# A change to a kernel

A Trainium2 kernel in raw Bass. Each change is traced through the code before it is run; then its result is given, and at the end why.

## The inputs

From the reference program:

~~~python
D_MODEL = 1024
BATCH = 1
SEQ = 512
DEPTH = 1
DEC_BATCH = 8
DEC_SEQ = 8
PAST_LEN = 1024
PAGE_SIZE = 128
HEAD_DIM = 64
ATTN_HEADS = 8
DILATED_GROUPS = ((128, 1), (512, 4), (2048, 16))
N_GROUPS = 3
ATTN_WIDTH = ATTN_HEADS * HEAD_DIM
RWKV_HEADS = 8
RWKV_WIDTH = RWKV_HEADS * HEAD_DIM
DECAY_LORA = 64
ICLR_LORA = 64
GATE_LORA = 128
D_FF = 2816
Q_BLOCK = 128
RMS_EPS = 1e-6
LN_X_EPS = 64e-5
ATTN_COLS = N_GROUPS * 3 * ATTN_WIDTH
SHIFT_SPLITS = (RWKV_WIDTH, 2 * RWKV_WIDTH, 3 * RWKV_WIDTH, 3 * RWKV_WIDTH + DECAY_LORA, 3 * RWKV_WIDTH + DECAY_LORA + ICLR_LORA)
SHIFT_COLS = 3 * RWKV_WIDTH + DECAY_LORA + ICLR_LORA + GATE_LORA
GATE_COLS = 2 * D_MODEL
IN_COLS = ATTN_COLS + SHIFT_COLS + GATE_COLS
kernel_name = 'hybrid_dilated_rwkv7_decoder_step'
~~~

The reference program's inputs, by name, type and shape:

~~~text
x_prompt: float32 [1, 512, 1024]
x_sample: float32 [8, 8, 1024]
cache_kv_w128: float32 [1, 8, 128, 2, 8, 64]
cache_kv_w512: float32 [1, 8, 512, 2, 8, 64]
cache_kv_w2048: float32 [1, 8, 1024, 2, 8, 64]
state_wkv: float32 [1, 8, 8, 64, 64]
state_shift: float32 [1, 8, 1792]
ffn1_norm: float32 [1, 1024]
ffn1_w_gate: float32 [1, 1024, 2816]
ffn1_w_up: float32 [1, 1024, 2816]
ffn1_w_down: float32 [1, 2816, 1024]
mix_norm: float32 [1, 1024]
w_in: float32 [1, 1024, 8448]
attn_q_norm: float32 [1, 3, 64]
attn_k_norm: float32 [1, 3, 64]
rwkv_mu: float32 [1, 1792]
rwkv_w0: float32 [1, 512]
rwkv_w_lora_up: float32 [1, 64, 512]
rwkv_a0: float32 [1, 512]
rwkv_a_lora_up: float32 [1, 64, 512]
rwkv_g_lora_up: float32 [1, 128, 512]
rwkv_k_k: float32 [1, 512]
rwkv_k_a: float32 [1, 512]
rwkv_r_k: float32 [1, 8, 64]
rwkv_ln_gain: float32 [1, 512]
rwkv_ln_bias: float32 [1, 512]
w_branch_attn: float32 [1, 512, 1024]
w_branch_rwkv: float32 [1, 512, 1024]
w_out: float32 [1, 1024, 1024]
ffn2_norm: float32 [1, 1024]
ffn2_w_gate: float32 [1, 1024, 2816]
ffn2_w_up: float32 [1, 1024, 2816]
ffn2_w_down: float32 [1, 2816, 1024]
~~~

## The kernel

This version passes the check below. Parts that the changes do not touch are left out, as marked.

~~~python
from contextlib import ExitStack
import numpy as np
import concourse.bass as bass
from concourse import mybir
F32 = mybir.dt.float32
F32R = mybir.dt.float32r
ALU = mybir.AluOpType
ACT = mybir.ActivationFunctionType
AX = mybir.AxisListType
D, FF = 1024, 2816
SEQ, DB, DS = 512, 8, 8
NS = DB * DS
NT = SEQ + NS
# ... lines 14 to 17 left out
CT = 4
DH = 64
# ... lines 20 to 24 left out
CH = 64
NCH = SEQ // CH
# ... lines 27 to 36 left out
                  ("lng", 4), ("lnb", 4), ("qg", 3), ("kg", 3), ("slp", 8), ("sls", 4), ("eps", 3)):
    COLS[_name] = _n
    _n += _w
NPAR = _n
KCOL = {}
# ... lines 42 to 48 stand in the diff
CFIRST = 3 * 128
XL = KD // 2
PIECE = (15, 18, 16)
# ... lines 52 to 58 stand in the diff
    c = np.zeros((128, NCONST), np.float32)
    def put(name, a):
        o, w = KCOL[name]
        c[:a.shape[0], o:o + w] = a
    r = np.arange(128)
    t, s = r[:, None], r[None, :]
    put("ident", np.eye(128))
    put("ones", np.ones((128, 128)))
    put("bones", (t // 64 == s // 64))
    for b in (2, 4, 8, 16, 32, 64):
        m = (t // b == s // b) & (t % b >= b // 2) & (s % b < b // 2)
# ... lines 70 to 75 stand in the diff
    put("SU8", (t // DS == s // DS) & (t < s))
    put("IU8", (t // DS == s // DS) & (t <= s))
    put("seq", (np.arange(64)[:, None] // DS == np.arange(8)[None, :]))
    reset = np.ones(NT)
    reset[0:SEQ:CH] = 0
    reset[SEQ::DS] = 0
    put("reset", np.broadcast_to(reset, (128, NT)))
# ... lines 83 to 96 left out
    row = np.arange(128)
# ... lines 98 to 110 left out
class Own:
    def __init__(self, eng, sem):
        self.eng, self.sem, self.base, self.k = eng, sem, 0, 0
    def __call__(self, ins):
        ins.then_inc(self.sem, 1)
# ... lines 116 to 118 left out
        self.saved, self.per = self.base + self.k, per
# ... lines 120 to 123 left out
class Drained:
    def __init__(self, eng):
        self.eng = eng
    def __call__(self, ins):
        self.eng.drain()
def build(nc, t):
    ctx = ExitStack()
    sems = {}
    def sem(name):
        if name not in sems:
            sems[name] = ctx.enter_context(nc.semaphore(name))
        return sems[name]
    def sb(c, name, shape, dt=F32):
        return c.enter_context(nc.sbuf_tensor(name, shape, dt))
    with ctx:
# ... lines 139 to 144 left out
        ps = ctx.enter_context(nc.psum_tensor("ps", [128, 8, 512], F32))
        o_rw, o_at = sb(ctx, "o_rw", [128, CT, NT]), sb(ctx, "o_at", [128, CT, NT])
        beside_x = ExitStack()
        x = sb(beside_x, "x", [128, KD, NT])
        def K(name, rows=128):
            o, w = KCOL[name]
            return con[0:rows, o:o + w]
# ... lines 152 to 166 left out
        with ExitStack() as c:
            LR, LM, ZZ, XX, XT = ([sb(c, "%s%d" % (n, h), [128, 512]) for h in range(2)]
# ... lines 169 to 171 left out
            UW, UG = sb(c, "u_wa", [128, NT]), sb(c, "u_g", [128, NT])
            SW, AA, CC, CX = (sb(c, n, [128, NT]) for n in ("sw", "aa", "cum", "cumx"))
            EP, EM, TT = (sb(c, n, [128, NT]) for n in ("exp_p", "exp_m", "tmp"))
            FM = sb(c, "fm", [128, 5, NT])
            KA, BH, KH, RH, UV = (FM[:, i] for i in range(5))
# ... lines 177 to 183 stand in the diff
            SV, SVP = sb(c, "sv", [128, CT, 5, NS]), sb(c, "svp", [128, CT, DB])
            SH, SH0 = sb(c, "sh", [128, SHT, 9]), sb(c, "sh0", [128, SHT, DB])
            GL = sb(c, "gl", [128, 512])
        with ExitStack() as c:
            QKV = sb(c, "qkv", [128, 3, 3, NT])
            work = sb(c, "work", [128, 4, NT])
            asq, arx, ary, art = (work[:, i] for i in range(4))
            SB = work[:, :, :].rearrange("p a n -> p (a n)")[:, 0:NKEY]
            VT, VR = sb(c, "vtok", [128, 4, 128]), sb(c, "vres", [128, 2, 4, 128])
            QP = sb(c, "qperm", [128, SEQ])
            VS = sb(c, "vsam", [64, 3, 128])
            PB = sb(c, "probs", [128, 2, 2, 512])
            VP = PB[:, 0].rearrange("p h (r n) -> p (h r) n", r=2)
            PT = [sb(c, "pt%d" % h, [128, 4, 128]) for h in range(2)]
            SPT = sb(c, "spt", [128, 12, 128])
            MSK, MSC = sb(c, "amask", [128, NMASK]), sb(c, "amask_scaled", [128, 2, 512])
# ... lines 200 to 206 stand in the diff
            return a[:, :, :].rearrange("p t n -> p (t n)")
        SLR, SLM, SZZ, SXX, SXT, SNK, SMK, SNB, SMV, SW1 = (a[0:64, :] for a in (
            LR[0], LM[0], ZZ[0], XX[0], XT[0], LM[1], ZZ[1], LR[1], XX[1], XT[1]))
        SUU = flat(W1)[0:64]
        TOS = [a[0:64, 0:512] for a in (CC, CX, EM, EP)]
        SPREAD = [[a[0:64, 0:512] for a in p] for p in ((UR, UK), (PR[0], PR[1]))]
        SXK, SU0 = XK[:, 0:256], SW[:, 0:256]
        SST = TOK[:, :, :, :].rearrange("p a t n -> p a (t n)")
# ... lines 215 to 225 left out
        def split_hi(act, P, par_, words):
# ... lines 227 to 229 left out
            nc.scalar.activation(w_hi[par_][:, 0:words], w_raw[par_][:, 0:words], ACT.Copy).then_inc(hi_done, 1)
# ... lines 231 to 239 left out
        def unit_slice(par_, a_hi, a_lo, kw, k, nk, b):
            wk = slice(kw * 128, (kw + 1) * 128)
            for w, a, first, end in ((w_hi, a_hi, True, False), (w_hi, a_lo, False, False), (w_lo, a_hi, False, True)):
                for c in range(2):
                    last = nc.tensor.matmul(ps[:, b + c, 0:HC], w[par_][:, wk], a[:, k, c * HC:(c + 1) * HC],
                                            start=(first and k == 0), stop=(end and k == nk - 1))
# ... lines 246 to 255 left out
        def keep_warm(bank, n):
            for _ in range(n):
                nc.tensor.matmul(ps[0:64, bank, 0:128], K("ident")[:, 0:64], K("ones"), start=True, stop=True)
# ... lines 259 to 266 left out
        def rsqrt_dve(own, dve, n, rx, ry, rt):
# ... lines 268 to 270 left out
            own(nc.vector.scalar_tensor_tensor(ry, rt, 1.5, ry, ALU.add, ALU.mult))
# ... lines 272 to 279 left out
        def sum_squares(pe, m, k, q, start=False, stop=False):
            pe.wait_ge(sem("sq_ready"), 8 * m + k + 1)
            for c in range(2):
                last = nc.tensor.matmul(ps[:, 4 + c, 0:HC], K("ones"), SQ[m][q][:, c * HC:(c + 1) * HC], start=start, stop=stop)
# ... lines 284 to 313 left out
        def norm_act(act, own, m):
# ... lines 315 to 318 left out
            for k in range(KD):
                act.wait_ge(sem("hf_ready"), 8 * m + k + 1)
                nc.scalar.activation(h_hi[:, k, :], hf[k % 2][:, :], ACT.Copy).then_inc(sem("h_hi_ready"), 1)
# ... lines 322 to 361 left out
        def ffn_act(act, f, P0):
            def pair(P, j, words):
# ... lines 364 to 369 left out
                nc.scalar.activation(g_hi[:, j, :], gt[:, :], ACT.Copy).then_inc(sem("g_hi_ready"), 1)
# ... lines 371 to 391 left out
        def ffn_dve(dve, f, P0):
            with dve.Fori(0, 2) as half:
# ... lines 394 to 404 left out
                with dve.Fori(0, 4) as j:
                    P = P0 + 15 * half + HALF + j
                    for q in range(2):
                        dve.wait_ge(unit_done, 2 * P + q + 1)
                        dve.wait_ge(evac[q], P)
                        nc.vector.scalar_tensor_tensor(two(x[:, 2 * j + q, :]), bank2(2 * q), 0.5, two(x[:, 2 * j + q, :]),
                                                       ALU.mult, ALU.add).then_inc(evac[q], 1)
# ... lines 412 to 420 left out
        def copy_cache(sp, g, i):
            rows, drop = PIECE[g], DS if g < 2 else 0
            sp.dma_start(t["cache_out%d" % g][:, bass.ds(i * rows, rows), :], t["cache%d" % g][:, bass.ds(i * rows + drop, rows), :])\
# ... lines 424 to 447 left out
                    some(half, 0, HALF, False)
                    some(half, 0, 4, True)
        def units_until(P, q):
            return 2 * P + q + 1
# ... lines 452 to 461 stand in the diff
            unit(pe, P_RW, 0, ready=("h_ready", 8, 0))
            unit(pe, P_RW, 1)
            pe.wait_ge(sem("lora_in_ready"), 2)
            with pe.Fori(0, 2) as cc:
                for c2 in range(2):
# ... lines 467 to 470 left out
                    def fill(slices):
                        nonlocal filled
                        for _ in range(slices):
                            P, q = gate_units((cc, c2))[filled // KD]
                            k = filled % KD
                            if k == 0:
                                unit_wait(pe, P, q)
                            last = unit_slice(q, h_hi, h_lo, k, k, KD, 2 * q)
                            if k == KD - 1:
                                last.then_inc(unit_done, 1)
                            filled += 1
                    pe.wait_ge(sem("lora_w%d" % c2), 16 * (cc + 1))
                    pe.wait_ge(sem("o_evac"), 1 + ct)
# ... lines 484 to 488 left out
                    fill(FILL["norm"])
                    pe.wait_ge(sem("kk_sq"), ct + 1)
                    pe.wait_ge(sem("gates_ready"), ct + 1)
                    for c in range(2):
                        last = nc.tensor.matmul(ps[:, 6 + c, 0:HC], K("bones"), TT[:, c * HC:(c + 1) * HC], start=True, stop=True)
                    last.then_inc(sem("kk_norm"), 1)
                    for a, arr, need in ((0, KA, 1), (1, BH, 2), (2, KH, 3), (3, UV, 4)):
                        fill(FILL["tokens"][a])
# ... lines 497 to 499 left out
                        for T in range(4):
                            last = nc.tensor.transpose(ps[:, 4 + a, T * 128:(T + 1) * 128], arr[:, T * 128:(T + 1) * 128], K("ident"))
                        last.then_inc(sem("tr_done"), 1)
                    fill(FILL["bonus"])
                    pe.wait_ge(sem("rk_ready"), ct + 1)
                    pe.wait_ge(sem("tok_a"), 2 * ct + 2)
                    for c in range(2):
                        last = nc.tensor.matmul(ps[:, 4 + c, 0:HC], K("bones"), TT[:, c * HC:(c + 1) * HC], start=True, stop=True)
# ... lines 508 to 527 left out
                    def product(n, h, lhs, rhs):
                        for T in range(4):
                            last = nc.tensor.matmul(ps[:, 4 + (2 * n + h) % 4, T * 128:(T + 1) * 128], lhs(T), rhs(T),
                                                    start=True, stop=True)
                        last.then_inc(sem("mat_done%d" % h), 1)
                    def cols(a):
                        return lambda T: a[:, T * 128:(T + 1) * 128]
                    for h in range(2):
                        bank_free(0, h)
                        product(0, h, lambda T: tile_of(KA, T, h), lambda T: tile_of(BH, T, h))
                    for h in range(2):
                        bank_free(1, h)
                        product(1, h, lambda T: tile_of(BH, T, h), lambda T: tile_of(KA, T, h))
                    n = 2
                    for lv in range(5):
                        fill(FILL["level"][lv])
                        for h in range(2):
# ... lines 545 to 550 left out
                            product(n, h, cols(LM[h]), cols(XT[h]))
# ... lines 552 to 566 left out
                    for lhs, rhs in ((KH, KA), (BH, RH), (KH, RH)):
                        for h in range(2):
                            bank_free(n, h)
                            product(n, h, lambda T: tile_of(lhs, T, h), lambda T: tile_of(rhs, T, h))
                        n += 1
                    assert n == NPROD
                    for h in range(2):
                        read(NPROD - 3, h)
                        read(NPROD - 2, h)
                        for T in range(4):
                            last = nc.tensor.matmul(ps[:, 6, T * 128 + 64 * h:T * 128 + 64 * h + 64], ZZ[h][:, T * 128:(T + 1) * 128],
                                                    TOK[:, 3, T, 64 * h:64 * h + 64], start=True, stop=True)
                    last.then_inc(sem("mv_done"), 1)
                    for h in range(2):
                        read(NPROD - 1, h)
                        for T in range(4):
# ... lines 583 to 588 stand in the diff
                        for T in range(4):
                            last = nc.tensor.matmul(ps[:, 7, T * 128 + 64 * h:T * 128 + 64 * h + 64], XT[h][:, T * 128:(T + 1) * 128],
# ... lines 591 to 623 stand in the diff
                act.wait_ge(unit_done, units_until(P, q))
                if not (isinstance(e, int) and e < 2):
                    act.wait_ge(sem("mixed"), e - 1)
                nc.scalar.activation(two(PR[q][:, :]), bank2(2 * q), ACT.Copy).then_inc(evac[q], 1)
                act.drain()
                act.wait_ge(evac[q], P + 1)
                nc.scalar.activation(SH[:, tile, :], PR[q][:, SEQ - 1:NT:DS], ACT.Copy).then_inc(sem("shift_kept"), 1)
# ... lines 631 to 640 left out
            with act.Fori(0, 2) as cc:
                own.enter(cc, 2 * 5)
                for c2 in range(2):
# ... lines 644 to 646 left out
                    def gate_out(n):
# ... lines 648 to 651 left out
                        nc.scalar.activation(two(GS[q][:, :]), bank2(2 * q), ACT.Copy).then_inc(evac[q], 1)
# ... lines 653 to 664 left out
                    own(nc.scalar.activation(EP[:, :], CC[:, :], ACT.Exp, scale=-C0))
# ... lines 666 to 671 left out
                    for a in range(2):
                        act.wait_ge(sem("tr_done"), 4 * ct + a + 1)
                        nc.scalar.activation(TOK[:, a].rearrange("p t n -> p (t n)"), ps[:, 4 + a, :], ACT.Copy).then_inc(sem("tok_a"), 1)
# ... lines 675 to 677 left out
                    nc.scalar.activation(SV[:, ct], FM[:, :, SEQ:NT], ACT.Copy)
                    own(nc.scalar.activation(SVP[:, ct], EP[:, SEQ + DS - 1:NT:DS], ACT.Copy))
                    act.wait_ge(sem("x_kept"), 16)
                    for h in range(2):
                        act.wait_ge(sem("mat_done%d" % h), NPROD * ct + 1)
                        nc.scalar.activation(LR[h][:, :], ps[:, 4 + h, :], ACT.Copy).then_inc(sem("mat_a%d" % h), 1)
                        act.drain()
                    for lv in range(5):
                        n = 2 + 3 * lv
                        for h in range(2):
                            act.wait_ge(sem("mat_done%d" % h), NPROD * ct + n + 1)
                            nc.scalar.activation(ZZ[h][:, :], ps[:, 4 + (2 * n + h) % 4, :], ACT.Copy).then_inc(sem("mat_a%d" % h), 1)
                            act.drain()
# ... lines 691 to 696 stand in the diff
                    gate_out(2)
# ... lines 698 to 704 stand in the diff
                        act.wait_ge(sem("gate_stored%d" % q), 16 * (2 * ct + 2))
                    act.wait_ge(sem("wkvp_stored"), 16 * (ct + 1))
                own.leave(2)
            act.wait_ge(sem("shift_kept"), SHT)
            act.dma_start(t["shift"], SH[:, :, :]).then_inc(sem("shift_stored"), 16)
# ... lines 710 to 715 stand in the diff
            def mix(P, q, out, mu, tile):
                p = PR[q]
                dve.wait_ge(evac[q], P + 1)
                V.tensor_tensor(out[:, 1:SEQ], p[:, 0:SEQ - 1], p[:, 1:SEQ], ALU.subtract)
                V.tensor_scalar(out[:, 0:1], p[:, 0:1], -1.0, None, ALU.mult)
                s, so = (a[:, SEQ:NT].rearrange("p (b t) -> p b t", t=DS) for a in (p, out))
                V.tensor_tensor(so[:, :, 1:DS], s[:, :, 0:DS - 1], s[:, :, 1:DS], ALU.subtract)
                own(V.tensor_tensor(so[:, :, 0], SH0[:, tile, :], s[:, :, 0], ALU.subtract))
                V.scalar_tensor_tensor(out, out, mu, p[:, :], ALU.mult, ALU.add).then_inc(sem("mixed"), 1)
# ... lines 725 to 727 left out
            with dve.Fori(0, 2) as cc:
                own.enter(cc, RW_OWN)
                for c2 in range(2):
# ... lines 731 to 737 left out
                    own(V.tensor_tensor_scan(CC[:, :], K("reset"), SW[:, :], 0.0, ALU.mult, ALU.add))
# ... lines 739 to 741 left out
                    own(V.scalar_tensor_tensor(UK[:, :], BH, 1.0, UK[:, :], ALU.add, ALU.mult))
# ... lines 743 to 752 left out
                    V.tensor_tensor(RH, UR[:, :], EP[:, :], ALU.mult).then_inc(sem("fm_ready"), 1)
# ... lines 754 to 756 left out
                    for a in range(2, 4):
                        dve.wait_ge(sem("tr_done"), 4 * ct + a + 1)
                        V.tensor_copy(TOK[:, a].rearrange("p t n -> p (t n)"), ps[:, 4 + a, :]).then_inc(sem("tok_d"), 1)
# ... lines 760 to 765 left out
                    def mask(name):
                        return K(name).unsqueeze(1).to_broadcast([128, 4, 128])
                    n_d = [0, 0]
                    def evac_d(h, ins):
                        ins.then_inc(sem("mat_d%d" % h), 1)
# ... lines 771 to 775 left out
                    for h in range(2):
                        dve.wait_ge(sem("mat_done%d" % h), NPROD * ct + 2)
                        evac_d(h, V.tensor_tensor(by_tile(XT[h][:, :]), by_tile(ps[:, 6 + h, :]), mask("m2T"), ALU.mult))
                        dve.wait_ge(sem("mat_a%d" % h), N_A * ct + 1)
                        own(V.tensor_tensor(by_tile(XX[h][:, :]), by_tile(LR[h][:, :]), mask("m2"), ALU.mult))
                        V.tensor_tensor(by_tile(XX[h][:, :]), by_tile(XX[h][:, :]), mask("ident"), ALU.add)
                        my(h)
                        V.tensor_tensor(by_tile(XT[h][:, :]), by_tile(XT[h][:, :]), mask("ident"), ALU.add)
                        V.tensor_tensor(by_tile(LM[h][:, :]), by_tile(LR[h][:, :]), mask(LEVELS[0]), ALU.mult)\
                            .then_inc(sem("inv_init%d" % h), 1)
                        dve.drain()
                    for lv in range(5):
                        n = 2 + 3 * lv
                        if lv < 4:
                            for h in range(2):
                                dve.wait_ge(sem("mat_done%d" % h), NPROD * ct + n + 1)
                                V.tensor_tensor(by_tile(LM[h][:, :]), by_tile(LR[h][:, :]), mask(LEVELS[lv + 1]), ALU.mult)\
                                    .then_inc(sem("lm_ready%d" % h), 1)
                                dve.drain()
                            for h in range(2):
# ... lines 796 to 800 left out
                                evac_d(h, V.tensor_tensor(XX[h][:, :], XX[h][:, :], ps[:, 4 + (2 * n + 2 + h) % 4, :], ALU.add))
                                evac_d(h, V.tensor_tensor(XT[h][:, :], XT[h][:, :], ps[:, 4 + (2 * n + 4 + h) % 4, :], ALU.add))
                        else:
                            for h in range(2):
                                dve.wait_ge(sem("mat_done%d" % h), NPROD * ct + n + 2)
                                my(h)
                                evac_d(h, V.tensor_tensor(XT[h][:, :], XT[h][:, :], ps[:, 4 + (2 * n + 2 + h) % 4, :], ALU.add))
                    for n, out, m in ((NPROD - 3, ZZ, "SU"), (NPROD - 2, LR, "IU"), (NPROD - 1, LM, "IU")):
                        for h in range(2):
                            dve.wait_ge(sem("mat_done%d" % h), NPROD * ct + n + 1)
                            evac_d(h, V.tensor_tensor(by_tile(out[h][:, :]), by_tile(ps[:, 4 + (2 * n + h) % 4, :]), mask(m), ALU.mult))
                    assert n_d == [N_D, N_D]
# ... lines 813 to 844 stand in the diff
                    last = nc.tensor.matmul(ps[0:64, bank, where(ct, h)], lhs(ct, h), rhs(ct, h), start=True, stop=True)
                last.then_inc(sem("smat"), 1)
            def scores(bank, a, b):
                for ct, h in HEADS:
                    last = nc.tensor.matmul(ps[0:64, bank + h, 64 * ct:64 * ct + 64], SV[rows_of(h), ct, a, :], SV[rows_of(h), ct, b, :],
# ... lines 850 to 855 left out
            for i, a in enumerate((0, 1, 2, 4)):
                for ct in range(CT):
                    last = nc.tensor.transpose(ps[0:64, 4 + i, 128 * ct:128 * ct + 128], SV[:, ct, a, :], K("ident"))
# ... lines 859 to 878 left out
            for ct, h in HEADS:
                last = nc.tensor.matmul(ps[rows_of(h), 5, 64 * ct:64 * ct + 64], TOS[0][:, hc(ct, h)], SXT[:, mc(ct, h)],
# ... lines 881 to 886 left out
            for ct, h in HEADS:
                for b in range(DB):
                    c = slice(64 * ct + 8 * b, 64 * ct + 8 * b + 8)
                    last = nc.tensor.matmul(ps[rows_of(h), 6, c], SST[rows_of(h), ct, 64 * b:64 * b + 64], SXK[rows_of(h), c],
# ... lines 891 to 893 left out
            for ct in range(CT):
                last = nc.tensor.transpose(ps[0:64, 7, 128 * ct:128 * ct + 128], SU0[:, 64 * ct:64 * ct + 64], K("ident"))
            last.then_inc(sem("smat"), 1)
            pe.wait_ge(sem("s_dve"), 6)
            for h in range(2):
                for ct in range(CT):
                    o = ps[rows_of(h), 4, 64 * ct:64 * ct + 64]
                    nc.tensor.matmul(o, SUU[:, hc(ct, h)], SNB[:, mc(ct, h)], start=(ct == 0), stop=False, skip_group_check=True)
                    nc.tensor.matmul(o, TOS[3][:, hc(ct, h)], SNK[:, mc(ct, h)], start=False, stop=True, skip_group_check=True)
                    for b in range(DB):
                        c = slice(64 * ct + 8 * b, 64 * ct + 8 * b + 8)
                        last = nc.tensor.matmul(ps[rows_of(h), 0, c], SST[rows_of(h), ct, 64 * b:64 * b + 64],
                                                SV[rows_of(h), ct, 3, 8 * b:8 * b + 8], start=True, stop=True)
            last.then_inc(sem("smat"), 1)
            for ct, h in HEADS:
# ... lines 909 to 911 left out
                o = ps[rows_of(h), 5 + ct % 2, :]
                nc.tensor.matmul(o, TOS[1][:, hc(ct, h)], SPREAD[h][0], start=True, stop=False)
                nc.tensor.matmul(o, TOS[2][:, hc(ct, h)], SPREAD[h][1], start=False, stop=True).then_inc(sem("s_dstate"), 1)
        def rwsam_act(act, own):
            def take(need, out, src):
                act.wait_ge(sem("smat"), need)
                nc.scalar.activation(out, src, ACT.Copy).then_inc(sem("s_act"), 1)
                act.drain()
            for i in range(2):
                act.wait_ge(sem("s_tr"), i + 1)
                nc.scalar.activation(TOS[i], ps[0:64, 4 + i, :], ACT.Copy).then_inc(sem("s_tok_a"), 1)
# ... lines 923 to 930 left out
            nc.scalar.activation(o_rw[:, :, SEQ:NT], ps[:, 4, 0:256].rearrange("p (c n) -> p c n", c=CT), ACT.Copy)\
# ... lines 932 to 936 left out
        def rwsam_dve(dve, own):
# ... lines 938 to 956 left out
            V.tensor_tensor(by_head(SXX), by_head(SXX), mask("ident"), ALU.add)
            V.tensor_tensor(by_head(SXT), by_head(SXT), mask("ident"), ALU.add)
# ... lines 959 to 968 left out
            V.tensor_tensor(SXT, SXT, ps[0:64, 7, :], ALU.add).then_inc(sem("s_dve"), 1)
# ... lines 970 to 979 left out
            V.tensor_tensor(SUU, SW1, ps[0:64, 7, :], ALU.add).then_inc(sem("s_dve"), 1)
# ... lines 981 to 988 left out
            seq = K("seq", 64).unsqueeze(2).to_broadcast([64, 8, 64])
            for ct in range(CT):
                for h in range(2):
                    if ct:
                        dve.wait_ge(sem("s_dstate"), 2 * ct + h - 1)
                    for a, src in ((0, SUU), (1, TOS[3])):
                        ins = V.tensor_tensor(by_head(SPREAD[h][a]), src[:, hc(ct, h)].unsqueeze(1).to_broadcast([64, 8, 64]),
                                              seq, ALU.mult)
                    ins.then_inc(sem("s_spread"), 1)
# ... lines 998 to 1001 left out
        def new_state(dve, own, ct):
# ... lines 1003 to 1006 left out
            V.tensor_tensor(s3, s3, SVP[:, ct, :].unsqueeze(2).to_broadcast([128, DB, DH]), ALU.mult).then_inc(sem("s_new"), 1)
# ... lines 1008 to 1056 left out
        def rwout_dve(dve, own):
# ... lines 1058 to 1066 left out
            for ct in range(CT):
# ... lines 1068 to 1074 left out
                V.tensor_tensor(two(o_rw[:, ct, :]), two(FT[:, :]), bank2(2 * (ct % 2)), ALU.mult).then_inc(sem("rw_out"), 1)
# ... lines 1076 to 1078 left out
        SBANK = ((4, 5), (6, 7))
        TBANK, OBANK = (0, 1), (2, 3)
        OUT_T, SOUT, SOUT_T = 4, 5, 6
# ... lines 1082 to 1094 left out
        def att_pe(pe):
            with pe.Fori(0, 2) as cc:
                for c2 in range(2):
# ... lines 1098 to 1123 left out
                                nc.tensor.transpose(ps[:, 6, 128 * T:128 * T + 128], QKV[:, 0, 2, 128 * T:128 * T + 128], K("ident"))
                            for j in range(3):
                                last = nc.tensor.transpose(ps[0:64, 7, 128 * j:128 * j + 128], QKV[:, j, 2, SEQ:NT], K("ident"))
# ... lines 1127 to 1184 left out
                                last = nc.tensor.transpose(ps[:, TBANK[h], 128 * i:128 * i + 128], a, K("ident"))
                            last.then_inc(sem("block_turned"), 1)
                    def mix(n):
# ... lines 1188 to 1192 left out
                        for h in range(2):
# ... lines 1194 to 1196 left out
                            for back in range(local):
                                nc.tensor.matmul(ob, PT[h][:, back, :], VT[:, n - back, dh], start=(h == 0 and back == 0), stop=False,
                                                 skip_group_check=True)
                            for pair in range(pairs):
                                w = 64 * min(2, n + 1 - 2 * pair)
                                for res in range(4):
                                    r = slice(32 * res, 32 * res + 32)
                                    last = nc.tensor.matmul(ps[r, OBANK[n % 2], dh], PT[h][0:w, local + pair, r],
                                                            VR[0:w, pair, res, dh], start=False, stop=(pair == pairs - 1),
                                                            skip_group_check=True)
# ... lines 1207 to 1221 left out
                            last = nc.tensor.transpose(ps[0:w, TBANK[tl % 2], 128 * i:128 * i + 128], SB[:, c:c + w], K("ident"))
# ... lines 1223 to 1226 left out
                        last = nc.tensor.transpose(ps[:, OUT_T, 128 * n:128 * n + 128], ON[:, n, :], K("ident"))
# ... lines 1228 to 1231 left out
                    for half in range(2):
                        def out_of(i):
                            return ps[32 * i:32 * i + 16, SOUT, 128 * half:128 * half + 128]
                        def rows(i):
# ... lines 1236 to 1248 left out
                        last = nc.tensor.transpose(ps[:, SOUT_T, 128 * e:128 * e + 128], OS[:, 128 * e:128 * e + 128], K("ident"))
                    last.then_inc(sem("os_tr"), 1)
        def att_act(act):
            own = Drained(act)
            nc.scalar.preload_act_table_set("natural_log_exp_and_others")
            with act.Fori(0, 2) as cc:
                for c2 in range(2):
# ... lines 1256 to 1260 left out
                    for P, q, n in at_units(cc, c2):
# ... lines 1262 to 1267 left out
                        nc.scalar.activation(two(QKV[:, g, kind, :]), bank2(2 * q), ACT.Copy).then_inc(evac[q], 1)
# ... lines 1269 to 1286 left out
                    for n in range(4):
# ... lines 1288 to 1293 left out
                        nc.scalar.activation(PT[0][:, 0:m, :].rearrange("p k n -> p (k n)"), ps[:, TBANK[0], 0:128 * m],
                                             ACT.Copy).then_inc(sem("pt_copied0"), 1)
                        act.drain()
                    for tl in range(3):
# ... lines 1298 to 1300 left out
                        ins = nc.scalar.activation(SPT[:, 4 * tl:4 * tl + full, :].rearrange("p k n -> p (k n)"), ps[:, b, 0:128 * full], ACT.Copy)
                        if full == 1:
                            ins = nc.scalar.activation(SPT[0:64, 9:12, :].rearrange("p k n -> p (k n)"), ps[0:64, b, 128:512], ACT.Copy)
                        ins.then_inc(sem("spt_copied"), 1)
# ... lines 1305 to 1308 left out
        def att_dve(dve):
# ... lines 1310 to 1318 left out
            with dve.Fori(0, 2) as cc:
                for c2 in range(2):
# ... lines 1321 to 1328 left out
                    def v_place(n):
# ... lines 1330 to 1332 left out
                        V.tensor_copy(VP[:, :, :].rearrange("p r (c g j) -> p g r c j", g=2, j=32)[:, g - 1],
                                      QKV[:, g, 2, 0:SEQ].rearrange("p (c j r) -> p r c j", j=32, r=4)).then_inc(sem("v_placed"), 1)
                        dve.drain()
                    def v_out(g):
                        dve.wait_ge(sem("v_tr"), 2 * hp + (1 if g == 2 else 2))
                        if g == 2:
                            for pair in range(2):
                                ins = V.tensor_copy(VR[:, pair].rearrange("p r n -> p (r n)"), ps[:, 6 + pair, :])
                        else:
                            V.tensor_copy(VT[:, :, :].rearrange("p t n -> p (t n)"), ps[:, 6, :])
                            ins = V.tensor_copy(VS[:, :, :].rearrange("p g n -> p (g n)"), ps[0:64, 7, 0:384])
                        ins.then_inc(sem("v_evac"), 1)
                        dve.drain()
                    def permuted():
                        V.tensor_copy(QP[:, :].rearrange("p (n r i) -> p n r i", n=4, r=4),
                                      QKV[:, 0, 0, 0:SEQ].rearrange("p (n i r) -> p n r i", n=4, r=4)).then_inc(sem("q_permuted"), 1)
                        dve.drain()
                    def spread():
                        for h in range(2):
# ... lines 1352 to 1355 left out
                            ins = V.tensor_copy(QA[r, :, :].rearrange("p g (b n) -> p g b n", n=16)[:, :, :, 8 * h:8 * h + 8], src)
                        ins.then_inc(sem("q_spread"), 1)
# ... lines 1358 to 1373 left out
                    def biased(n):
# ... lines 1375 to 1378 left out
                        for h in range(2):
                            c = cols_of(n)
                            ins = V.tensor_tensor_reduce(PB[:, n % 2, h, c], ps[:, SBANK[n % 2][h], c], MSC[:, h, c], -1.0, 3.0e38,
                                                         ALU.add, ALU.min, nmx[:, n % 2, h:h + 1])
                        ins.then_inc(sem("block_biased"), 1)
# ... lines 1384 to 1392 left out
                    for n in range(4):
# ... lines 1394 to 1410 left out
                        for h in range(2):
                            ins = V.tensor_scalar(ON[:, n, 64 * h:64 * h + 64], ps[:, OBANK[n % 2], 64 * h:64 * h + 64],
                                                  rsum[:, n % 2, h:h + 1], None, ALU.mult)
                        ins.then_inc(sem("block_scaled"), 1)
# ... lines 1415 to 1420 left out
                    for e in range(4):
                        r = slice(32 * e, 32 * e + 16)
                        ins = V.tensor_copy(OS[r, :], ps[r, SOUT, 0:256])
                    ins.then_inc(sem("os_ready"), 1)
                    dve.wait_ge(sem("os_tr"), hp + 1)
                    for h in range(2):
                        r = rows_of(h)
                        ins = V.tensor_copy(o_at[r, hp, SEQ:NT].rearrange("p (b t) -> p b t", t=DS),
                                            ps[r, SOUT_T, 0:256].rearrange("p (b n) -> p b n", n=32)[:, :, 8 * h:8 * h + 8])
                    ins.then_inc(sem("so_evac"), 1)
# ... lines 1431 to 1439 left out
        def merge_act(act):
            for k in range(8):
                src = o_at[:, k, :] if k < 4 else o_rw[:, k - 4, :]
                nc.scalar.activation(o_hi[:, k, :], src, ACT.Copy).then_inc(sem("o_hi_ready"), 1)
                act.drain()
            with act.Fori(0, 4) as jj:
                for q in range(2):
# ... lines 1447 to 1453 left out
                    nc.scalar.activation(m_hi[:, j, :], mA[:, :], ACT.Copy).then_inc(sem("m_hi_ready"), 1)
                    act.drain()
            splits_and_squares(act, 2, P_OUT, W8)
        def merge_dve(dve, own):
# ... lines 1458 to 1463 left out
            with dve.Fori(0, 4) as jj:
                own.enter(jj, 2)
                for q in range(2):
# ... lines 1467 to 1474 left out
                    V.tensor_tensor(mA[:, :], mA[:, :], sR[:, :], ALU.add).then_inc(sem("mrg_ready"), 1)
# ... lines 1476 to 1482 left out
            with dve.Fori(0, 4) as jj:
                for q in range(2):
                    P = P_OUT + jj
                    dve.wait_ge(unit_done, 2 * P + q + 1)
                    V.tensor_tensor(two(x[:, 2 * jj + q, :]), two(x[:, 2 * jj + q, :]), bank2(2 * q), ALU.add).then_inc(evac[q], 1)
# ... lines 1488 to 1659 left out
    for ct in range(CT):
# ... lines 1661 to 1679 left out
        np.broadcast_to(np.array([RMS_EPS, KK_EPS, LN_EPS], f32), (128, 3))], axis=1)
# ... lines 1681 to 1716 left out
~~~

## The check

Each version is built for the chip and then run in the instruction-level simulator with its race detector on. The run must end, and the outputs must be finite and agree with the reference within bounds. A version can fail by a data race, a semaphore race, a deadlock, NaN or inf, wrong values, a read of memory that it has not written, or a refusal by the build. The simulator fills memory that was never written with NaN and refuses most reads of bytes that still belong to an earlier tile. The race detector takes semaphore waits and drains, with what follows from them, as order. Queue order serves between TensorE's matmuls and transposes, except in the row-tile case below; on another engine it does not order a compute instruction's write after an earlier compute instruction's read, whatever the distance. It also counts as data races, when nothing orders them, two engines on one PSUM bank and 32-partition quadrant, reads included; two matmuls from different row tiles of one tiling mode into one bank and quadrant; and two Pool instructions in which different Q7 cores both read or both write the same 16 partitions, the cores being counted from each operand's start partition. A wait on an engine's compute instruction covers its earlier compute instructions. Most reads of SBUF or PSUM bytes last written under another tensor's name are refused, padding included.

## Change 1, to the kernel above

~~~diff
--- before.py
+++ after.py
@@ -42,7 +42,7 @@
 _n = 0
 for _name, _w in (("ident", 128), ("ones", 128), ("bones", 128), ("m2T", 128), ("m2", 128), ("m4", 128), ("m8", 128),
                   ("m16", 128), ("m32", 128), ("m64", 128), ("SU", 128), ("IU", 128), ("SU8", 64), ("IU8", 64),
-                  ("seq", 8), ("reset", NT)):
+                  ("seq", 8), ("id2", 64), ("reset", NT)):
     KCOL[_name] = (_n, _w)
     _n += _w
 NCONST = _n
@@ -52,7 +52,7 @@
 N_PIECE = 8 + 28 + 64
 QKV_ORDER = ((0, 0), (0, 1), (1, 2), (2, 2), (1, 0), (1, 1), (2, 0), (2, 1), (0, 2))
 WARM = 3
-FILL = {"norm": 5, "tokens": (10, 1, 0, 0), "bonus": 0, "level": (0, 0, 0, 0, 0), "mv": 2, "xk": 2, "chunk": (1, 1, 1, 1, 2, 2, 2, 2)}
+FILL = {"norm": 5, "tokens": (10, 1, 0, 0), "bonus": 0, "level": (1, 1, 1, 1, 0), "mv": 2, "xk": 2, "chunk": (1, 1, 1, 1, 1, 1, 1, 1)}
 LEVELS = ("m4", "m8", "m16", "m32", "m64")
 NMASK = 512 + NKEY
 def constants():
@@ -70,6 +70,7 @@
         put("m%d" % b, m)
         if b == 2:
             put("m2T", m.T)
+    put("id2", (t % 64 == s[:, :64]))
     put("SU", (t // CH == s // CH) & (t < s))
     put("IU", (t // CH == s // CH) & (t <= s))
     t, s = t[:64], s[:, :64]
@@ -177,7 +178,7 @@
             TOK = sb(c, "tok", [128, 4, 4, 128])
             MV, W1 = sb(c, "mv", [128, 4, 128]), sb(c, "w1", [128, 4, 128])
             XK, UU = sb(c, "xk", [128, 512]), sb(c, "uu", [128, 4, 128])
-            ST, STP = sb(c, "st", [128, NCH + 1, DH]), sb(c, "stp", [128, DH])
+            ST, XTK, GG = sb(c, "st", [128, NCH + 1, DH]), sb(c, "xtk", [128, 4, 128]), sb(c, "gg", [128, 2, 4, 128])
             BN = sb(c, "bonus", [128, CT, NT])
             GS = [sb(c, "gate_out%d" % i, [128, NT]) for i in range(2)]
             LO = [sb(c, "lora%d" % i, [128, 128]) for i in range(2)]
@@ -200,7 +201,8 @@
             QB = sb(c, "qblk", [128, 3, DB, 32])
             QA = sb(c, "qall", [128, 3, 128])
             KV = [sb(c, "kv%d" % i, [128, 1152]) for i in range(DB)]
-            OS, ON = sb(c, "osam", [128, 256]), sb(c, "onorm", [128, 4, 128])
+            OS = sb(c, "osam", [128, 256])
+            ON = work[:, :, :].rearrange("p a n -> p (a n)")[:, 1792:2304].rearrange("p (n d) -> p n d", n=4)
             nmx, lsum, rsum = (sb(c, n, [128, 2, 2]) for n in ("nmx", "lsum", "rsum"))
             smx, sls, gap = (sb(c, n, [128, 1]) for n in ("smx", "sls", "gap"))
         def flat(a):
@@ -452,10 +454,13 @@
         PRODS = ["A", "D"] + ["A", "D", "D"] * 4 + ["A", "D"] + ["D", "D", "D"]
         NPROD = len(PRODS)
         N_A, N_D = PRODS.count("A"), PRODS.count("D")
+        IN_BANK = (7, 4)
         def rw_units(i):
             return [(P_CT + 7 * i[0] + (7 * i[1] + n) // 2, (7 * i[1] + n) % 2, n) for n in range(3)]
         def gate_units(i):
             return [(P_CT + 7 * i[0] + (7 * i[1] + n) // 2, (7 * i[1] + n) % 2) for n in range(3, 7)]
+        def rows_of(h):
+            return slice(64 * h, 64 * h + 64)
         def tile_of(a, T, h):
             return a[64 * h:64 * h + 64, T * 128:(T + 1) * 128]
         def rwkv_pe(pe):
@@ -583,6 +588,11 @@
                             last = nc.tensor.matmul(ps[64 * h:64 * h + 64, 4, T * 128:(T + 1) * 128], TOK[:, 0, T, 64 * h:64 * h + 64],
                                                     XT[h][:, T * 128:(T + 1) * 128], start=True, stop=True)
                     last.then_inc(sem("xk_done"), 1)
+                    for h in range(2):
+                        for T in range(4):
+                            last = nc.tensor.matmul(ps[:, 5, T * 128 + 64 * h:T * 128 + 64 * h + 64], XT[h][:, T * 128:(T + 1) * 128],
+                                                    TOK[:, 0, T, 64 * h:64 * h + 64], start=True, stop=True)
+                    last.then_inc(sem("xtk_done"), 1)
                     fill(FILL["mv"])
                     pe.wait_ge(sem("mv_evac"), ct + 1)
                     for h in range(2):
@@ -591,33 +601,57 @@
                                                     MV[:, T, 64 * h:64 * h + 64], start=True, stop=True)
                     last.then_inc(sem("w1_done"), 1)
                     fill(FILL["xk"])
+                    pe.wait_ge(sem("xtk_evac"), ct + 1)
+                    for T in range(4):
+                        for e in range(2):
+                            tok = slice(64 * e, 64 * e + 64)
+                            last = nc.tensor.matmul(ps[:, 5 + e, 128 * T:128 * T + 128], XTK[tok, T, :], TOK[tok, 1, T, :],
+                                                    start=True, stop=True)
+                    last.then_inc(sem("gg_done"), 1)
                     pe.wait_ge(sem("xk_evac"), ct + 1)
                     pe.wait_ge(sem("w1_evac"), ct + 1)
-                    for ch in range(NCH):
-                        r0, T = 64 * (ch % 2), ch // 2
+                    nc.tensor.matmul(ps[:, 4, 0:8], K("ident"), W1[:, 0, 0:8], start=True, stop=True)
+                    for e in range(2):
+                        rows = rows_of(e)
+                        for T in range(4):
+                            for h in range(2):
+                                o = ps[rows_of(h), IN_BANK[e], 64 * T:64 * T + 64]
+                                nc.tensor.matmul(o, TOK[rows, 2, T, rows_of(h)], TOK[rows, 3, T, rows_of(h)], start=(T == 0),
+                                                 stop=False, skip_group_check=True)
+                                last = nc.tensor.matmul(o, TOK[rows, 1, T, rows_of(h)], W1[rows, T, rows_of(h)], start=False, stop=False,
+                                                        skip_group_check=True)
+                    last.then_inc(sem("inflow_done"), 1)
+                    fill(FILL["chunk"][0])
+                    pe.wait_ge(sem("gg_evac"), ct + 1)
+                    for ch in range(1, NCH):
+                        e, T = ch % 2, ch // 2
                         pe.wait_ge(sem("st_ready"), 1 + NCH * ct + ch)
+                        nc.tensor.matmul(ps[:, IN_BANK[e], 64 * T:64 * T + 64], GG[:, e, T, :], ST[:, ch, :], start=False, stop=True,
+                                         skip_group_check=True).then_inc(sem("ds_done"), 1)
+                        if ch == 1:
+                            for h in range(2):
+                                rows = rows_of(h)
+                                for k in range(4):
+                                    nc.tensor.matmul(ps[rows, 5, k * 128:(k + 1) * 128], TOK[:, 3, k, rows],
+                                                     LM[h][:, k * 128:(k + 1) * 128], start=(k == 0), stop=False, skip_group_check=True)
                         for h in range(2):
-                            last = nc.tensor.matmul(ps[:, 4 + h, 0:64], XK[64 * h:64 * h + 64, 128 * T:128 * T + 128],
-                                                    ST[64 * h:64 * h + 64, ch, :], start=True, stop=True)
-                        last.then_inc(sem("u_done"), 1)
-                        nc.tensor.matmul(ps[:, 6, 0:128], TOK[r0:r0 + 64, 2, T, :], TOK[r0:r0 + 64, 3, T, :], start=True, stop=False)
+                            rows = rows_of(h)
+                            nc.tensor.matmul(ps[rows, 5, ch * 64:ch * 64 + 64], ST[rows, ch, :], RH[rows, ch * 64:ch * 64 + 64],
+                                             start=False, stop=False, skip_group_check=True)
                         fill(FILL["chunk"][ch])
-                        pe.wait_ge(sem("u_ready"), NCH * ct + ch + 1)
-                        last = nc.tensor.matmul(ps[:, 6, 0:128], TOK[r0:r0 + 64, 1, T, :], UU[r0:r0 + 64, T, :], start=False, stop=True)
-                        last.then_inc(sem("ds_done"), 1)
                     assert filled == 4 * KD
                     for h in range(2):
-                        rows = slice(64 * h, 64 * h + 64)
+                        for ch in range(NCH):
+                            e, T = ch % 2, ch // 2
+                            last = nc.tensor.matmul(ps[64 * e:64 * e + 64, 6 + h, 64 * T:64 * T + 64],
+                                                    XK[rows_of(h), 64 * ch:64 * ch + 64], ST[rows_of(h), ch, :], start=True, stop=True)
+                        last.then_inc(sem("u_done"), 1)
+                    for h in range(2):
+                        rows = rows_of(h)
+                        pe.wait_ge(sem("u_ready"), 2 * ct + h + 1)
                         for T in range(4):
-                            o = ps[rows, 7, T * 128:(T + 1) * 128]
-                            nc.tensor.matmul(o, UU[:, T, rows], LR[h][:, T * 128:(T + 1) * 128], start=(T == 0), stop=False,
-                                             skip_group_check=True)
-                            nc.tensor.matmul(o, TOK[:, 3, T, rows], LM[h][:, T * 128:(T + 1) * 128], start=False, stop=False,
-                                             skip_group_check=True)
-                            for e in range(2):
-                                ch = 2 * T + e
-                                last = nc.tensor.matmul(ps[rows, 7, ch * 64:ch * 64 + 64], ST[rows, ch, :], RH[rows, ch * 64:ch * 64 + 64],
-                                                        start=False, stop=True, skip_group_check=True)
+                            last = nc.tensor.matmul(ps[rows, 5, T * 128:(T + 1) * 128], UU[:, T, rows], LR[h][:, T * 128:(T + 1) * 128],
+                                                    start=False, stop=True, skip_group_check=True)
                     last.then_inc(sem("o_done"), 1)
         def rwkv_act(act, own):
             def take(P, q, n, e, tile):
@@ -691,6 +725,9 @@
                     act.wait_ge(sem("mv_done"), ct + 1)
                     nc.scalar.activation(MV[:, :, :].rearrange("p t n -> p (t n)"), ps[:, 6, :], ACT.Copy).then_inc(sem("mv_evac"), 1)
                     act.drain()
+                    act.wait_ge(sem("xtk_done"), ct + 1)
+                    nc.scalar.activation(XTK[:, :, :].rearrange("p t n -> p (t n)"), ps[:, 5, :], ACT.Copy).then_inc(sem("xtk_evac"), 1)
+                    act.drain()
                     act.wait_ge(sem("w1_done"), ct + 1)
                     nc.scalar.activation(W1[:, :, :].rearrange("p t n -> p (t n)"), ps[:, 7, :], ACT.Copy).then_inc(sem("w1_evac"), 1)
                     act.drain()
@@ -698,7 +735,7 @@
                     act.wait_ge(sem("st_ready"), 1 + NCH * ct + NCH)
                     act.dma_start(t["wkv_p"][ct], ST[:, NCH, :]).then_inc(sem("wkvp_stored"), 16)
                     act.wait_ge(sem("o_done"), ct + 1)
-                    nc.scalar.activation(o_rw[:, ct, 0:SEQ], ps[:, 7, :], ACT.Copy).then_inc(sem("o_evac"), 1)
+                    nc.scalar.activation(o_rw[:, ct, 0:SEQ], ps[:, 5, :], ACT.Copy).then_inc(sem("o_evac"), 1)
                     act.drain()
                     gate_out(3)
                     for q in range(2):
@@ -710,6 +747,7 @@
         def rwkv_dve(dve, own):
             V = nc.vector
             dve.wait_ge(sem("masks_loaded"), 16)
+            V.memset(GG[:, :, :, :].rearrange("p e t n -> p (e t n)"), 0.0)
             V.memset(ST[:, 0, :], 0.0).then_inc(sem("st_ready"), 1)
             dve.drain()
             dve.wait_ge(sem("rw_loaded"), 32)
@@ -813,32 +851,34 @@
                     dve.wait_ge(sem("xk_done"), ct + 1)
                     V.tensor_copy(XK[:, :], ps[:, 4, :]).then_inc(sem("xk_evac"), 1)
                     dve.drain()
+                    dve.wait_ge(sem("gg_done"), ct + 1)
+                    for h in range(2):
+                        rows = rows_of(h)
+                        ins = V.tensor_tensor(GG[rows, :, :, rows], ps[rows, 5:7, :].rearrange("p e (t n) -> p e t n", n=128)[:, :, :, rows],
+                                              K("id2")[rows].unsqueeze(1).unsqueeze(1).to_broadcast([64, 2, 4, DH]), ALU.add)
+                    ins.then_inc(sem("gg_evac"), 1)
+                    dve.drain()
+                    dve.wait_ge(sem("inflow_done"), ct + 1)
+                    for ch in range(NCH):
+                        e, T = ch % 2, ch // 2
+                        if ch:
+                            dve.wait_ge(sem("ds_done"), (NCH - 1) * ct + ch)
+                        V.tensor_scalar(ST[:, ch + 1, :], ps[:, IN_BANK[e], 64 * T:64 * T + 64], EP[:, 64 * ch + 63:64 * ch + 64], None,
+                                        ALU.mult).then_inc(sem("st_ready"), 1)
+                        dve.drain()
                     dve.wait_ge(sem("w1_evac"), ct + 1)
-                    for ch in range(NCH):
-                        r0, T = 64 * (ch % 2), ch // 2
-                        end = EP[:, 64 * ch + 63:64 * ch + 64]
-                        dve.wait_ge(sem("st_ready"), 1 + NCH * ct + ch)
-                        own(V.tensor_scalar(STP[:, :], ST[:, ch, :], end, None, ALU.mult))
-                        dve.wait_ge(sem("u_done"), NCH * ct + ch + 1)
-                        V.tensor_tensor(UU[r0:r0 + 64, T, :].rearrange("p (h n) -> p h n", h=2), ps[r0:r0 + 64, 4:6, 0:64],
-                                        W1[r0:r0 + 64, T, :].rearrange("p (h n) -> p h n", h=2), ALU.add)\
-                            .then_inc(sem("u_ready"), 1)
-                        dve.drain()
-                        dve.wait_ge(sem("ds_done"), NCH * ct + ch + 1)
-                        for h in range(2):
-                            r = slice(64 * h, 64 * h + 64)
-                            ins = V.scalar_tensor_tensor(ST[r, ch + 1, :], ps[r, 6, r], end[r], STP[r, :], ALU.mult, ALU.add)
-                        ins.then_inc(sem("st_ready"), 1)
+                    for h in range(2):
+                        dve.wait_ge(sem("u_done"), 2 * ct + h + 1)
+                        V.tensor_tensor(UU[:, :, rows_of(h)], ps[:, 6 + h, 0:256].rearrange("p (t n) -> p t n", n=DH),
+                                        W1[:, :, rows_of(h)], ALU.add).then_inc(sem("u_ready"), 1)
                         dve.drain()
                 own.leave(2)
-        RW_OWN = 2 * (3 + 1 + 2 + 3 + 1 + 1 + 2 + NCH)
+        RW_OWN = 2 * (3 + 1 + 2 + 3 + 1 + 1 + 2)
         HEADS = [(ct, h) for ct in range(CT) for h in range(2)]
         def hc(ct, h):
             return slice(128 * ct + 64 * h, 128 * ct + 64 * h + 64)
         def mc(ct, h):
             return slice(256 * h + 64 * ct, 256 * h + 64 * ct + 64)
-        def rows_of(h):
-            return slice(64 * h, 64 * h + 64)
         def rwsam_pe(pe):
             def heads(bank, lhs, rhs, where=mc):
                 for ct, h in HEADS:
~~~

### Trace

1. Hunks in order.
 - Constants: "id2" (64 columns) is added before "reset"; NCONST grows by 64.
 - FILL: level becomes (1, 1, 1, 1, 0), chunk becomes eight ones.
 - SBUF: STP goes, XTK [128,4,128] and GG [128,2,4,128] come. ON becomes columns 1792:2304 of `work`.
 - IN_BANK = (7, 4); `rows_of` moves up.
 - PE: xtk product in bank 5, gg in banks 5 and 6, inflow in banks 7 and 4, state chain, output in bank 5, u in banks 6 and 7. New semaphores xtk_done, gg_done, inflow_done; ds_done, u_done and u_ready are recounted.
 - ACT: XTK copy (xtk_evac); o_rw is read from bank 5.
 - DVE: GG memset, GG copy plus id2 (gg_evac), new chain, two UU adds; RW_OWN loses NCH.

2. id2. `put("id2", (t % 64 == s[:, :64]))` stands before `t, s = t[:64], s[:, :64]`, so its shape is (128, 64) and it repeats the identity on both halves. It lies beyond CFIRST = 384; DVE opens with a wait on masks_loaded. It is written before its read, assuming the left-out load covers NCONST.

3. Fill count. 5 + (10+1) + 0 + 4 + 2 + 2 + 8 = 32 = 4*KD, so the assert holds. Does moving the start of gate unit 2 (slice 16) into level 0 deadlock? It needs evacuation of gate unit 0, which has the same parity. ACT calls gate_out(2) after the W1 copy, and the printed ACT lines from the x_kept wait to there hold no earlier gate_out, so gate_out(0) and (1) are ahead of the levels. DVE has no left-out place for a weight split after the levels either. Unit 2 ends at fill "xk" (slice 24), before PE waits for w1_evac. Unit 3 starts at `fill(FILL["chunk"][0])`; whatever gate_out(2) supplies depends on unit 2, which is done. No cycle is seen.

4. Algebra. Old: S' = end*(S + K^T V + B^T(W1 + X S)). New inflow: `TOK[...2]`^T `TOK[...3]` + `TOK[...1]`^T W1. XTK = XT^T TOK0, the transpose of XK. The gg product is XTK^T TOK1; the same-head blocks plus id2 give GG, and GG^T S = S + B^T X S. `tensor_scalar` multiplies by EP[:, 64*ch+63]. The two agree. Cross-head blocks of GG stay at the memset zeros, since only `GG[rows, :, :, rows]` is written. At ch = 0 the state is the memset zero, so omitting its product and its output term is exact.

5. Banks before the chain. NPROD = 19: n=16 uses banks 4,5; n=17 uses 6,7; n=18 uses 4,5. xk writes bank 4 after read(18,0), and after read(18,1) for h=1; xtk in bank 5 follows both reads. ACT reads bank 5 under xtk_done, while PE writes W1 in bank 7 and DVE reads bank 4. gg writes bank 5 after xtk_evac and bank 6 after mv_evac. While DVE reads 5 and 6, PE waits xk_evac and w1_evac and then writes 7 and 4, but neither 5 nor 6. No shared bank.

6. Row tiles. gg: e=0 (rows 0-63) goes only to bank 5, e=1 only to bank 6. Inflow: e=0 only to bank 7, e=1 only to bank 4. u: row tile h goes only to bank 6+h. Is bank 7 hit by inflow row tile 0 and then u row tile 1 without order? inflow_done to DVE to st_ready to the PE wait orders them. Bank 6, gg row tile 1 then u row tile 0: gg_done, then gg_evac, orders them. In bank 5, row tile h writes only quadrants of head h. The products of n=17 and n=18 are separated from the later row tiles by the reads.

7. has_written bits. Inflow T=0 starts each head's quadrants of the bank. Later T find clear bits and overwrite, and the second matmul adds; the chain matmul with start=False adds over all 128 partitions. The small ident matmul touches bank 4 columns 0:8, after xk_evac, and is cleared by the following start. In bank 5, k=0 starts each head, k=1..3 overwrite, and the ST and UU terms add. The Trainium skill's PSUM page states this rule: one start clears the whole bank over the written quadrants, and clear elements are overwritten. u uses start=True everywhere on disjoint columns, which keeps earlier data.

8. Chain by hand, ct=0. DVE ch=0 reads bank 7 after inflow_done, st_ready = 2. PE ch=1 waits 2, writes bank 4, ds_done = 1; DVE waits 7*0+1. PE ch=2 waits 3, writes bank 7, which DVE read at ch=0. Middle, ch=4: st_ready 5, ds_done 4. Last, ch=7: st_ready 8, ds_done 7, then DVE gives 9, the value ACT waits for. ct=1 begins with ds_done 7, and DVE waits 8 at ch=1. u_done and u_ready rise by 2 per ct and are waited at 2*ct+h+1. All match.

9. End of a ct. u to bank 7 follows PE's ch=7 wait, which covers DVE's ch=6 read of bank 7; DVE's ch=7 read is on bank 4. DVE reads bank 6 while PE writes bank 7. The last UU products wait u_ready, after which banks 4, 6 and 7 have been read. The next ct waits `o_evac`, 1 + ct, which now protects bank 5. After the loop, the sample transposes go through banks 4 to 7 with no printed wait inside; the guard must be among the left-out lines that run before them, and then covers bank 5 as well as 7.

10. SBUF reuse over iterations. ST, XK and GG are rewritten by DVE only after later PE increments that cover the old reads. EP is rewritten by ACT after its st_ready wait, which covers DVE's last scalar read. ST[:, NCH] is protected by wkvp_stored. The own calls lose one per chunk, and RW_OWN loses NCH likewise.

11. Operands. The GG add has three free dims (2, 4, 64), one PSUM input, and equal start partitions 0 or 64. UU add: [128,4,64] on all three operands, and partition 64e with tile T is token 128T+64e, as UU needs. Matmul operands share their start partitions.

12. ON over `work`. Columns 1792:2304 lie inside art (1728:2304). Could art or SB clobber ON? The SPT tiles, 9*128 + 3*64, suggest that SB ends at 1344. art serves the q/k normalisation, which the scores of block 0 need. In the next hp DVE writes art after its os_tr wait, and os_tr follows PE's ON transposes. Both views carry the name `work`. The order holds on the printed lines; the exact art uses are left out.

13. Space. The recurrent scope grows by 2048+4096-256 plus 256 for id2 = 6144 bytes per partition; the attention scope changes by 256-2048. Totals cannot be formed. The GG memset is early, and its order against the former phase's buffers is in lines left out.

14. Forecast. The riskiest new access is the output accumulation in bank 5 beside the alternating banks 7 and 4; `pe.wait_ge(sem("gg_evac"), ct + 1)` and the st_ready waits close it. No printed line yields a fault. What remains is unseen space, the early memset and art's reuse. The version is expected to pass.

Verdict before the run: it passes the check (chance of passing: 77 in 100).

### Result

The version passed the check. It also gave the right result on a Trainium2 chip.

## Why change 1 passed

A near version failed with a data race:

~~~text
PsumBankConflict: PSUM bank conflict (core 0): PE WRITE(ps) and the earlier PE WRITE(ps) both use PSUM bank 7, partitions 0-31, and nothing orders them: the earlier instruction is PE instruction #3818 and engine PE is only synchronized with PE instructions through #3780. PSUM collision: two Tensor Engine matmuls from different row tiles (stationary operands at SBUF partitions 0 and 64, tiling mode 64x64) write the same PSUM bank quadrant (partitions 0-63 and 0-63) without ordering. The PE array runs different row tiles of one tiling mode concurrently; on trn2 this is NRT error 1004 (PSUM_COLLISION) at 4 or more fp32 columns per matmul and silently wrong sums at 1-2 columns.
[cut]
~~~

From that version to this one (the hunks that bear on the fault; 4 others are left out):

~~~diff
--- before.py
+++ after.py
@@ -455,4 +455,5 @@
         NPROD = len(PRODS)
         N_A, N_D = PRODS.count("A"), PRODS.count("D")
+        IN_BANK = (7, 4)
         def rw_units(i):
             return [(P_CT + 7 * i[0] + (7 * i[1] + n) // 2, (7 * i[1] + n) % 2, n) for n in range(3)]
@@ -610,13 +611,11 @@
                     pe.wait_ge(sem("xk_evac"), ct + 1)
                     pe.wait_ge(sem("w1_evac"), ct + 1)
+                    nc.tensor.matmul(ps[:, 4, 0:8], K("ident"), W1[:, 0, 0:8], start=True, stop=True)
                     for e in range(2):
                         rows = rows_of(e)
                         for T in range(4):
-                            nc.tensor.matmul(ps[rows, 4, T * 128:(T + 1) * 128], TOK[:, 3, T, rows], LM[e][:, T * 128:(T + 1) * 128],
-                                             start=(T == 0), stop=False, skip_group_check=True)
-                        for T in range(4):
                             for h in range(2):
-                                o = ps[rows_of(h), 7, 128 * T + 64 * e:128 * T + 64 * e + 64]
-                                nc.tensor.matmul(o, TOK[rows, 2, T, rows_of(h)], TOK[rows, 3, T, rows_of(h)], start=(e == 0 and T == 0),
+                                o = ps[rows_of(h), IN_BANK[e], 64 * T:64 * T + 64]
+                                nc.tensor.matmul(o, TOK[rows, 2, T, rows_of(h)], TOK[rows, 3, T, rows_of(h)], start=(T == 0),
                                                  stop=False, skip_group_check=True)
                                 last = nc.tensor.matmul(o, TOK[rows, 1, T, rows_of(h)], W1[rows, T, rows_of(h)], start=False, stop=False,
@@ -628,9 +627,15 @@
                         e, T = ch % 2, ch // 2
                         pe.wait_ge(sem("st_ready"), 1 + NCH * ct + ch)
-                        nc.tensor.matmul(ps[:, 7, 64 * ch:64 * ch + 64], GG[:, e, T, :], ST[:, ch, :], start=False, stop=True,
+                        nc.tensor.matmul(ps[:, IN_BANK[e], 64 * T:64 * T + 64], GG[:, e, T, :], ST[:, ch, :], start=False, stop=True,
                                          skip_group_check=True).then_inc(sem("ds_done"), 1)
+                        if ch == 1:
+                            for h in range(2):
+                                rows = rows_of(h)
+                                for k in range(4):
+                                    nc.tensor.matmul(ps[rows, 5, k * 128:(k + 1) * 128], TOK[:, 3, k, rows],
+                                                     LM[h][:, k * 128:(k + 1) * 128], start=(k == 0), stop=False, skip_group_check=True)
                         for h in range(2):
                             rows = rows_of(h)
-                            nc.tensor.matmul(ps[rows, 4, ch * 64:ch * 64 + 64], ST[rows, ch, :], RH[rows, ch * 64:ch * 64 + 64],
+                            nc.tensor.matmul(ps[rows, 5, ch * 64:ch * 64 + 64], ST[rows, ch, :], RH[rows, ch * 64:ch * 64 + 64],
                                              start=False, stop=False, skip_group_check=True)
                         fill(FILL["chunk"][ch])
@@ -856,7 +861,8 @@
                     dve.wait_ge(sem("inflow_done"), ct + 1)
                     for ch in range(NCH):
+                        e, T = ch % 2, ch // 2
                         if ch:
                             dve.wait_ge(sem("ds_done"), (NCH - 1) * ct + ch)
-                        V.tensor_scalar(ST[:, ch + 1, :], ps[:, 7, 64 * ch:64 * ch + 64], EP[:, 64 * ch + 63:64 * ch + 64], None,
+                        V.tensor_scalar(ST[:, ch + 1, :], ps[:, IN_BANK[e], 64 * T:64 * T + 64], EP[:, 64 * ch + 63:64 * ch + 64], None,
                                         ALU.mult).then_inc(sem("st_ready"), 1)
                         dve.drain()
~~~

The most fragile place is the inflow block. Its stationary operands are `TOK[rows, 2, T, rows_of(h)]` and `TOK[rows, 1, T, rows_of(h)]` with `rows = rows_of(e)`, so e=0 is row tile 0 and e=1 is row tile 64. No wait stands between the two passes over e. For one h, both write the same two quadrants.

The line that keeps this right is `o = ps[rows_of(h), IN_BANK[e], 64 * T:64 * T + 64]` with `IN_BANK = (7, 4)`: row tile 0 fills only bank 7, row tile 64 only bank 4.

The near version wrote `ps[rows_of(h), 7, 128 * T + 64 * e:128 * T + 64 * e + 64]`, both row tiles in bank 7 on disjoint columns. Its message names bank 7, stationary partitions 0 and 64, mode 64x64 and output partitions 0-63, which fits the h=0 products of e=0 and e=1. The printed lines put that pair in bank 7 with no wait between them; which T #3818 belongs to is not shown.

The rule comes from the message and the Trainium skill's PSUM page: different row tiles of one tiling mode must not write one bank and quadrant unordered, and disjoint columns do not help.

The chain and the DVE read follow with `ps[:, IN_BANK[e], 64 * T:64 * T + 64]`. Later reuse of bank 7 by u's row tile 64 is ordered through `inflow_done` and `st_ready`.

The trace in hindsight. The forecast was right, and step 6 decided it: it assigns inflow e=0 to bank 7 and e=1 to bank 4, and orders the later u row tiles through waits. One sentence of step 6 is too broad: "In bank 5, row tile h writes only quadrants of head h" holds for the output accumulation alone. The gg products of row tile 0 write all four quadrants of bank 5, and the later ST products of row tile 64 write two of those; the `gg_evac` wait orders them. Recounted: fills 5+11+0+4+2+2+8 = 32; ds_done 7 per ct; st_ready 9 at the end of ct=0; growth 6144 bytes.

Step 14 ranks the bank 5 accumulation as riskiest, while the near run failed at the inflow that step 6 had closed.

Steps 9 (the guard before the sample phase), 12 (exact uses of `art`), 13 (space, early GG memset) and partly 2 and 3 rested on left-out lines. The pass settles space and those orders for the checker. The purpose of the small `K("ident")` matmul into bank 4 stays unexplained.

To carry over. When a change adds matmuls of one tiling mode whose stationary operands start at partitions 0 and 64, list bank and output quadrant for each row tile, and require a separate bank or quadrant, or a semaphore wait or an explicit drain that covers the earlier row tile's matmuls; disjoint columns and queue order are not enough.
